# A change to a kernel

A Trainium2 kernel in raw Bass. Each change is traced through the code before it is run; then its result is given, and at the end why.

## The inputs

From the reference program:

~~~python
D_MODEL = 1024
BATCH = 1
SEQ = 128
DEPTH = 1
DEC_BATCH = 1
DEC_SEQ = 512
PAST_LEN = 128
GRID_W = 64
M_HEADS = 8
M_DK = 64
M_DV = 128
M_WIDTH = M_HEADS * M_DV
CHUNK = 64
A_HEADS = 16
KV_HEADS = 4
GROUP = A_HEADS // KV_HEADS
HEAD_DIM = 64
A_WIDTH = A_HEADS * HEAD_DIM
ROPE_THETA = 10000.0
Q_BLOCK = 128
D_FF = 2816
N_MOD = 9
EPS = 1e-6
MIX_SIZES = (M_HEADS * M_DK, M_HEADS * M_DK, M_WIDTH, M_WIDTH, 4 * M_HEADS,
             A_WIDTH, KV_HEADS * HEAD_DIM, KV_HEADS * HEAD_DIM, 2 * D_MODEL)
D_PROJ = sum(MIX_SIZES)
kernel_name = "hybrid_mlstm_gqa_flow_step"
_drawn_inputs = setup_inputs
def setup_inputs(seed: int = 0) -> dict:
    key = jax.random.key(seed)
    ks = jax.random.split(key, 24)
    nrm = jax.random.normal
    f_bias_base = jnp.stack([jnp.zeros((M_HEADS,)), jnp.linspace(3.0, 6.0, M_HEADS)])
    return {
        "x_prompt": nrm(ks[0], (BATCH, SEQ, D_MODEL), jnp.float32),
        "x_sample": nrm(ks[1], (DEC_BATCH, DEC_SEQ, D_MODEL), jnp.float32),
        "c": nrm(ks[2], (DEC_BATCH, D_MODEL), jnp.float32),
        "cache_k": nrm(ks[3], (DEC_BATCH, DEPTH, PAST_LEN, KV_HEADS, HEAD_DIM), jnp.float32),
        "cache_v": nrm(ks[4], (DEC_BATCH, DEPTH, PAST_LEN, KV_HEADS, HEAD_DIM), jnp.float32),
        "state_C": 0.5 * nrm(ks[5], (DEC_BATCH, DEPTH, 2, M_HEADS, M_DK, M_DV), jnp.float32),
        "state_n": 0.5 * nrm(ks[6], (DEC_BATCH, DEPTH, 2, M_HEADS, M_DK), jnp.float32),
        "state_m": 0.5 * nrm(ks[7], (DEC_BATCH, DEPTH, 2, M_HEADS), jnp.float32),
        "c_ctx": nrm(ks[8], (D_MODEL,), jnp.float32),
        "w_mod": 0.5 * D_MODEL ** -0.5 * nrm(ks[9], (DEPTH, D_MODEL, N_MOD * D_MODEL), jnp.float32),
        "b_mod": 0.02 * nrm(ks[10], (DEPTH, N_MOD * D_MODEL), jnp.float32),
        "norm_pre": 1.0 + 0.05 * nrm(ks[11], (DEPTH, 3, D_MODEL), jnp.float32),
        "norm_post": 1.0 + 0.05 * nrm(ks[12], (DEPTH, 3, D_MODEL), jnp.float32),
        "ffn_w_in": D_MODEL ** -0.5 * nrm(ks[13], (DEPTH, 2, D_MODEL, 2 * D_FF), jnp.float32),
        "ffn_w_out": D_FF ** -0.5 * nrm(ks[14], (DEPTH, 2, D_FF, D_MODEL), jnp.float32),
        "w_in_mix": D_MODEL ** -0.5 * nrm(ks[15], (DEPTH, D_MODEL, D_PROJ), jnp.float32),
        "mlstm_gate_bias": f_bias_base + 0.1 * nrm(ks[16], (DEPTH, 2, 2, M_HEADS), jnp.float32),
        "mlstm_norm": 1.0 + 0.05 * nrm(ks[17], (DEPTH, M_WIDTH), jnp.float32),
        "qk_norm": 1.0 + 0.05 * nrm(ks[18], (DEPTH, 2, HEAD_DIM), jnp.float32),
        "w_branch_m": M_WIDTH ** -0.5 * nrm(ks[19], (DEPTH, M_WIDTH, D_MODEL), jnp.float32),
        "w_branch_a": A_WIDTH ** -0.5 * nrm(ks[20], (DEPTH, A_WIDTH, D_MODEL), jnp.float32),
        "w_out": D_MODEL ** -0.5 * nrm(ks[21], (DEPTH, D_MODEL, D_MODEL), jnp.float32),
    }
def setup_inputs(seed=0):
    import zlib
    import numpy as np
    out = dict(_drawn_inputs(seed))
    spreads = {}
    factors = {'cache_k': 4.358,
     'cache_v': 3.71,
     'state_C': 4.986,
     'state_n': 8.0,
     'state_m': 8.0,
     'norm_post': 2.973,
     'mlstm_norm': 4.148}
    for name, (base, spread) in spreads.items():
        noise = np.random.default_rng([zlib.crc32(name.encode()), seed]).standard_normal(out[name].shape)
        drawn = base * np.exp(spread * noise) if base else spread * noise
        out[name] = __import__('jax').numpy.asarray(drawn.astype(out[name].dtype))
    for name, factor in factors.items():
        out[name] = (out[name] * factor).astype(out[name].dtype)
    return out
~~~

## The kernel

This version passes the check below. Parts that the changes do not touch are left out, as marked.

~~~python
from contextlib import ExitStack
import numpy as np
import concourse.bass as bass
from concourse import mybir
F32 = mybir.dt.float32
F32R = mybir.dt.float32r
ALU = mybir.AluOpType
ACT = mybir.ActivationFunctionType
AX = mybir.AxisListType
P = 128
D = 1024
KC = D // P
TP, TS = 128, 512
N = TP + TS
# ... lines 15 to 17 left out
NT = N // P
HALF = N // 2
DH = D // 2
# ... lines 21 to 43 left out
GROUPS = ((0, slice(0, TP)), (1, slice(TP, N)))
# ... lines 45 to 49 left out
KH = KC // 2
HCOLS = (slice(0, HALF), slice(HALF, N))
OUT_BANKS = (((4, 5, 6, 0, 1), (2, 3, 4, 5, 6)), ((2, 3, 4, 5, 6), (0, 1, 7, 2, 3)))
ROW_TILES = (6, 8, 6)
TURNED = ((0, 1), (2, 3), (0, 1), (1, 3), (5, 7))
L_GATE, L_MQ, L_MK, L_MV, L_MO, L_GM, L_GA, L_AV, L_AK, L_AQ, L_BM, L_BA, L_OUT, L_END = np.cumsum(
# ... lines 56 to 58 left out
FFN_TILES = 2 * NJ + KC * 2 + ROW_TILES[0]
T_MIX = FFN_TILES
# ... lines 61 to 70 left out
AHEAD = 2
A_FILL = 4 * KC - AHEAD
A_READY = 3 * KC
SWAP = [(n + 16) % 32 for n in range(32)]
STATES = ((0, 0), (1, 0), (0, 1), (1, 4), (0, 2), (1, 3), (0, 3), (1, 2))
# ... lines 76 to 86 stand in the diff
        return [(f, j) for f in range(2) for j in range(nj)]
    pairs = [[(f, j + o) for f in range(2) for o in range(2)] for j in range(0, nj - 2, 2)]
    return [s for p in pairs for s in p] + [(f, nj - 2 + o) for o in range(2) for f in range(2)]
class Tile:
    def __init__(self, c, i=0):
        self.c, self.i = c, i
        self.raw, self.slot = c % RAWS, c % 2
        self.bank = 1 if T_ONE <= c < T_TWO else c % 2
        if c in (2, T_MIX + 2, T_MIX + 3, T_FFN1 + 2, T_FFN1 + 3):
            self.bank = 2 + c % 2
        self.n = 4 * i + c
        self.quad = i + c // 4
        self.pair = 2 * i + c // 2
    def plus(self, k):
        return Tile(self.c + k, self.i)
def build(nc, a):
    ctx = ExitStack()
    with ctx:
# ... lines 105 to 128 left out
        roots = place("roots", [P, 4])
# ... lines 130 to 159 left out
        y = at("y", [P, NT, D], F32, r1)
        y2 = at("y2", [P, NT, D], F32, h_at + KC * row)
        post_t = at("post_t", [P, D], F32, sq_at)
        post_t0 = at("post_t0", [P, D], F32, sa_at)
        junk = at("junk", [P, D], F32, sb_at)
        h_full = at("h_full", [P, KC, P], F32, sa_at)
        x_tok = at("x_tok", [P, NT, D], F32, x_at)
# ... lines 167 to 187 left out
        rows_w = [[[at(f"row_w{l}_{u}_{n}", [P, KC, P], F32R, row_home(l, u)[n]) for n in range(2)]
                   for u in range(nu)] for l, nu in enumerate((3, 5, 4))]
# ... lines 190 to 250 left out
        row_y = (y, y2, y2)
# ... lines 252 to 257 left out
        psum = ctx.enter_context(nc.psum_tensor("psum", [P, 8, 512], F32))
# ... lines 259 to 262 left out
        def row_out(c):
            return psum[:, 4 + 2 * (c % 2):6 + 2 * (c % 2), :]
        def by_halves(v):
            return v.rearrange("p (f n) -> p f n", f=2)
# ... lines 267 to 275 left out
        def row_weights(l, u, base):
            if l == 2:
                if u == 0:
                    return whi[(base + 1) % 2], wlo[(base + 1) % 2]
                return (xhi[0], xlo[0]) if u == 5 else rows_w[2][u - 1]
            if u < 3:
                return ((xhi[0], xlo[0]), (xhi[1], xlo[1]), ow2)[u]
            if l == 1 and u == 3:
                return whi[base % 2], wlo[base % 2]
            return rows_w[l][(0, 1, 2)[u - 3] if l == 0 else (1, 0, 2, 3)[u - 4]]
# ... lines 286 to 295 left out
        def of_tokens(i):
            left, right = HCOLS
            if i in (0, 2, 5):
                ks, cols = ((slice(0, KH), left), None, (slice(KH, KC), left), None, None, (slice(KH, KC), right))[i]
# ... lines 300 to 329 left out
        tile_done = sem("tile_done")
        ev = [sem("ev0"), sem("ev1")]
# ... lines 332 to 346 left out
        out_done, row_done, y_ev = sem("out_done"), sem("row_done"), sem("y_ev")
        root_in, ry, rx = sem("root_in"), sem("ry"), sem("rx")
        post_turned, post_rows_in, post_kept = sem("post_turned"), sem("post_rows_in"), sem("post_kept")
        post_in, y_scaled = sem("post_in"), sem("y_scaled")
        xn_in, xn_t, h_sum, row_hi = sem("xn_in"), sem("xn_t"), sem("h_sum"), sem("row_hi")
        pre_t, pre_h, h_rdy = sem("pre_t"), sem("pre_h"), sem("h_rdy")
        pre_hi = sem("pre_hi")
        x_upd = sem("x_upd")
# ... lines 355 to 383 left out
        def _(sp):
# ... lines 385 to 413 left out
            def load_post(l):
                for g, to in enumerate((post_t0, post_t)):
                    src = a["post_keep"][l, :, g:g + 1, :].rearrange("k g p -> g k p").broadcast_to([P, KC, P])
                    sp.dma_start(to[:, :].rearrange("q (k p) -> q k p", k=KC), src).then_inc(post_in, 16)
            def ffn(f, base):
                it = 0
                j0 = 0
                for p, nj in enumerate(PHASES):
# ... lines 422 to 446 left out
                    elif f == 1 and p == 0:
                        load_in(0)
                        load_in(1)
                        sp.wait_ge(x_upd, 2 * NT)
                        sp.dma_start(a["x_keep"], x_tok[:, :, :].rearrange("p c d -> p (c d)")).then_inc(x_spill, 16)
# ... lines 452 to 459 left out
                    if f == 0 and p == 0:
                        sp.wait_ge(pre_t, KC)
                        sp.dma_start(x_tok[:, :, :].rearrange("p c d -> p (c d)"), a["x_tok"]).then_inc(x_back, 16)
# ... lines 463 to 467 left out
                    if p == 2:
                        last = Tile(base - 1)
                        sp.wait_ge(ev[last.slot], last.pair + 1)
                        load_post(2 * f)
                    if f == 1 and p == 2:
                        sp.wait_ge(tile_done, Tile(base - 1).n + 3)
                        sp.wait_ge(x_spill, 32)
                        sp.dma_start(x_tok[:, :, :].rearrange("p c d -> p (c d)"), a["x_keep"]).then_inc(x_back, 16)
# ... lines 476 to 479 left out
            def keep(i):
                t = Tile(T_MIX + L_MO + i)
                sp.wait_ge(ev[t.slot], t.pair + 1)
# ... lines 483 to 496 left out
            sp.wait_ge(x_upd, NT)
            sp.dma_start(a["x_keep"], x_tok[:, :, :].rearrange("p c d -> p (c d)")).then_inc(x_spill, 16)
# ... lines 499 to 544 left out
            sp.dma_start(x_tok[:, :, :].rearrange("p c d -> p (c d)"), a["x_keep"]).then_inc(x_back, 16)
            ffn(1, T_FFN1)
            xo = a["o_x"].rearrange("p (c d) -> p c d", c=NT)
            for n in range(NT + 1):
                c, cols = min(n, NT - 1), slice(0, D) if n < NT - 1 else slice((n - NT + 1) * DH, (n - NT + 2) * DH)
                sp.wait_ge(x_upd, 2 * NT + n + 1)
                sp.dma_start(xo[:, c, cols], x_tok[:, c, cols]).then_inc(out_st, 16)
            sp.wait_ge(out_st, 16 * (NT + 1))
        @block.tensor
        def _(pe):
            mm, tp = pe.matmul, pe.transpose
            def seven(g, n, base):
                gt, ut = pair_tiles(base, n)
                for i in range(7):
# ... lines 559 to 562 left out
                    if i == 0:
                        pe.wait_ge(ev[ut.slot], ut.pair - 1)
# ... lines 565 to 581 left out
            def project(t, nk, hi, lo, ready=None, first=0, ks=None, past=0, w=None):
                wh, wl = w or (whi[t.slot], wlo[t.slot])
                pe.wait_ge(raw_free, t.n + 1 + RAWS)
                pe.wait_ge(ev[t.slot], t.pair - past)
                if T_ONE <= t.c <= T_TWO:
                    before = t.plus(-1)
                    pe.wait_ge(ev[before.slot], before.pair + 1)
                for k in ks or range(nk):
                    if ready is not None:
                        pe.wait_ge(ready, first + k + 1)
                    for h in range(2):
                        cols = slice(h * HALF, (h + 1) * HALF)
                        out = half_out(t.bank, h)
                        mm(out, wh[:, k, :], hi[:, k, cols], start=(k == 0), stop=False)
                        mm(out, wh[:, k, :], lo[:, k, cols], start=False, stop=False)
                        last = mm(out, wl[:, k, :], hi[:, k, cols], start=False, stop=(k == nk - 1))
                if ks is None or ks.stop == nk:
# ... lines 599 to 602 left out
            def first_three():
                for step in range(KC + LAGS[-1]):
# ... lines 605 to 608 left out
                    for u, lag in enumerate(LAGS):
# ... lines 610 to 627 left out
            def turn_rows(l, c):
# ... lines 629 to 631 left out
                elif c == 4:
                    pe.wait_ge(y_ev, NT * (l + 1))
                for k in range(KC):
                    last = tp(turned_out(c, k), row_y[l][:, c, k * P:(k + 1) * P], ident)
                last.then_inc(xn_t, 1)
# ... lines 637 to 647 stand in the diff
                        before = Tile(base - 3)
# ... lines 649 to 655 stand in the diff
                            pe.wait_ge(raw_free, Tile(base + u).n + 1 + RAWS)
                        if c == 0 and f == 0:
                            pe.wait_ge(ready, first + j + 1)
                        if l < 2 and c >= 2 and n == 3:
                            turn_rows(l, c - 2)
                        out = row_out(c)[:, f, :]
                        mm(out, hi[:, j, tok], wh[:, o, :], start=(j == 0), stop=False)
                        mm(out, hi[:, j, tok], wl[:, o, :], start=False, stop=False)
# ... lines 664 to 670 stand in the diff
                wh, wl = wide(whi[t.slot]), wide(wlo[t.slot])
                pe.wait_ge(raw_free, t.n + 1 + RAWS)
                def evicted(c):
                    before = Tile(base + c)
                    pe.wait_ge(ev[before.slot], before.pair + 1)
# ... lines 676 to 685 left out
                def passes(c, o):
                    j, out = 2 * (v % 4) + o, psum[:, OUT_BANKS[f][half][c], :]
                    tok = slice(c * P, (c + 1) * P)
# ... lines 689 to 744 left out
            pe.sem_inc(tile_done, 2)
# ... lines 746 to 755 left out
            def first_four(l, base):
                pe.wait_ge(h_rdy, KC + NT * l + 3)
                for u in range(4):
                    t = Tile(base + u)
                    if u == 2:
                        pe.wait_ge(y_ev, NT * (l + 1))
# ... lines 762 to 772 left out
            def ffn(f, base):
                it, j0 = 0, 0
                for p, nj in enumerate(PHASES):
# ... lines 776 to 843 left out
            def mv_tile(v):
# ... lines 845 to 847 left out
                def bank_free(c):
                    if f == 0 and c in (0, 2):
                        before = t.plus(c // 2 - 2)
                        pe.wait_ge(ev[before.slot], before.pair + 1)
# ... lines 852 to 857 left out
                    elif f == 1 and c > 2:
                        before = t.plus((-4, -2)[c - 3])
                        pe.wait_ge(ev[before.slot], before.pair + 1)
# ... lines 861 to 878 left out
            def turn(jb):
                l = L_MK + jb if jb < 4 else L_AV + jb - 4
                t = Tile(T_MIX + l)
                pe.wait_ge(ev[t.slot], t.pair + 1)
# ... lines 883 to 916 left out
            for s, (d, c) in enumerate(STATES):
# ... lines 918 to 922 left out
                else:
                    before = Tile(T_MIX + L_MO - 1)
                    pe.wait_ge(ev[before.slot], before.pair + 1)
# ... lines 926 to 995 left out
            def qk_stats(n):
                t = Tile(T_MIX + L_AK + n)
                pe.wait_ge(ev[t.slot], t.pair + 1)
# ... lines 999 to 1080 left out
            def a_half(m, h, out, ks):
                t = Tile(T_MIX + L_BA + m)
                cols = HCOLS[h]
                for k in ks:
                    mm(out, whi[t.slot][:, k, :], m_hi[:, k, cols], start=(k == 0), stop=False)
                    mm(out, whi[t.slot][:, k, :], m_lo[:, k, cols], start=False, stop=False)
                    last = mm(out, wlo[t.slot][:, k, :], m_hi[:, k, cols], start=False, stop=(k == KC - 1))
# ... lines 1088 to 1090 left out
            def fill_a(f):
                m, part = f // 2, f % 2
                t = Tile(T_MIX + L_BA + m)
                if part == 0:
                    pe.wait_ge(raw_free, t.n + 1 + RAWS)
                    pe.wait_ge(ha_lo, A_READY)
                    if m == 0:
                        before = t.plus(-1)
                        pe.wait_ge(ev[before.slot], before.pair + 1)
# ... lines 1100 to 1104 left out
            def fill(f):
                m, h, part = f // 4, f // 2 % 2, f % 2
                t = Tile(T_MIX + L_BM + m)
                if part == 0:
                    if h == 0:
                        pe.wait_ge(raw_free, t.n + 1 + RAWS)
                        pe.wait_ge(mg_lo, KC)
                        if m >= 1:
                            before = t.plus(-1)
                            pe.wait_ge(ev[before.slot], before.pair + 1)
                    else:
                        pe.wait_ge(half_ev, m + 1)
                cols = slice(h * HALF, (h + 1) * HALF)
                out = psum[:, FILL_BANK, 0:HALF]
                for k in range(4 * part, 4 * part + 4):
                    mm(out, whi[t.slot][:, k, :], a_hi[:, k, cols], start=(k == 0), stop=False)
                    mm(out, whi[t.slot][:, k, :], a_lo[:, k, cols], start=False, stop=False)
                    last = mm(out, wlo[t.slot][:, k, :], a_hi[:, k, cols], start=False, stop=(k == KC - 1))
                if part == 1:
                    last.then_inc(tile_done if h else half_done, 1)
            for l in (L_BM - 2, L_BM - 1):
                t = Tile(T_MIX + l)
                pe.wait_ge(ev[t.slot], t.pair + 1)
# ... lines 1128 to 1153 left out
        def _(act):
            fn, copy = act.activation, act.copy
            def split(t, to=None, after=None):
                act.wait_ge(raw_in[t.raw], 16 * (t.quad + 1))
                act.wait_ge(tile_done, t.n + 1 if after is None else after)
                copy((to or whi[t.slot])[:, :, :], raw[t.raw][:, :, :]).then_inc(w_hi, 1)
# ... lines 1160 to 1175 left out
            def seven(g, n, base, first, last, rows_next):
# ... lines 1177 to 1180 left out
                def pair_high(m, before):
                    up = pair_tiles(base, m)[1]
                    act.wait_ge(ev[up.slot], up.pair + 1)
                    copy(g_hi[:, m, :], sb[before][:, :]).then_inc(g_hi_s, 1)
# ... lines 1185 to 1203 left out
                else:
                    t = Tile(base + 2 * n + 2)
                    act.wait_ge(prod_done, KEEP + 5 * g + 5)
                    split(t, row_weights(2, 0, t.c)[0] if rows_next else None, 0)
                if not last:
                    prod_high(g + 1, 2, n + 1, base)
                act.wait_ge(dve_sums, KEEP + 6 * g + 6)
# ... lines 1211 to 1218 stand in the diff
            def token_high(j):
                if j < 2:
                    act.wait_ge(tok_sum, KEEP + (3, 5)[j])
                else:
# ... lines 1223 to 1226 left out
            def inv_root(n):
                fn(halves(rb[:, :]), both(2), ACT.Ln, bias=epsc[:, 0:1]).then_inc(rb_ln, 1)
                act.wait_ge(rb_ln, n + 1)
                fn(rb[:, :], rb[:, :], ACT.Exp, scale=-0.5).then_inc(rb_ready, 1)
# ... lines 1231 to 1233 left out
            def root(l, c, src, slot, count, out, half=None):
                of = slice(0, D) if half is None else slice(half * DH, (half + 1) * DH)
                to = junk[:, of] if half is not None or l != 1 or slot else by_halves(junk[:, :])
# ... lines 1237 to 1239 left out
                if half == 0:
                    fn(sums[:, 4:5], one, ACT.Identity, bias=epsc[:, 0:1], scale=1.0 / D).then_inc(root_in, 1)
                    act.wait_ge(root_in, count + 2)
                    return
                bias = epsc[:, 0:1] if half is None else sums[:, 4:5]
                fn(one, one, ACT.Ln, bias=bias, scale=1.0 / D).then_inc(root_in, 1)
                act.wait_ge(root_in, count + 2)
                fn(roots[:, 2 * slot + c % 2:2 * slot + c % 2 + 1], one, ACT.Exp, scale=-0.5).then_inc(out, 1)
            def root_y(l, c, base):
                n = NT * l + c
                if l == 1:
                    act.wait_ge(*((row_done, (NT - 1) * l + c + 1) if c < NT - 1 else
                                  (tile_done, Tile(base + ROW_TILES[l] - 1).n + 3)))
                    root(l, c, row_out(c), 0, 4 * n, ry)
                else:
                    act.wait_ge(y_ev, n + 1)
                    root(l, c, row_y[l][:, c, :], 0, 4 * n if l == 0 else 4 * NT * 2 + 2 * c, ry)
            def normed(l, c):
                n = NT * l + c
                act.wait_ge(x_upd, n + 1)
                root(l, c, x_tok[:, c, :], 1, 4 * n + 2, rx)
            def next_high(l, c):
# ... lines 1262 to 1265 left out
                for k in range(KC):
                    last = fn(h_full[:, k, :], turned_out(c, k), ACT.Identity,
                              bias=mod[:, 3 * (l + 1) * KC + k, g:g + 1], scale=pre_s[:, l + 1, k, g:g + 1])
                last.then_inc(h_sum, 1)
                act.wait_ge(h_sum, n + 1)
                copy(stages[l + 1][0][:, :, c * P:(c + 1) * P], h_full[:, :, :]).then_inc(row_hi, 1)
            def border(l, base, nxt):
# ... lines 1273 to 1279 stand in the diff
                if l == 0:
                    first_split(0, ended)
                    first_split(1, ended)
                if l != 1:
# ... lines 1284 to 1305 left out
                for half in range(2):
                    act.wait_ge(y_ev, NT * l + c + half + 1)
                    root(l, c, y2[:, c, half * DH:(half + 1) * DH], 0, 4 * NT * 2 + 2 * c + 2 * half, ry, half)
# ... lines 1309 to 1311 left out
            def first_normed():
                take_rows(0)
                for k in range(KC):
# ... lines 1315 to 1318 left out
                    for g, cols in GROUPS:
                        last = fn(sb[k % 2][:, cols], xn[:, k, cols], ACT.Identity,
                                  bias=mod[:, k, g:g + 1], scale=pre_s[:, 0, k, g:g + 1])
# ... lines 1322 to 1344 left out
            def ffn(f, base):
                it, j0 = 0, 0
                for p, nj in enumerate(PHASES):
                    def tiles_in(i, past=0, peeled=False, mods=True, last=False, entry=False, start=False):
                        for u in range(4):
# ... lines 1350 to 1374 left out
                            if u % 2:
                                act.wait_ge(ev[t.slot], t.pair + 1)
# ... lines 1377 to 1399 left out
                    def take_out(half, cs=range(NT)):
                        for c in cs if p == 0 else ():
# ... lines 1402 to 1404 left out
                            one = copy(row_y[2 * f][:, c, half * DH:(half + 1) * DH], psum[:, OUT_BANKS[f][half][c], :])
# ... lines 1406 to 1427 left out
            def take_values(t, f):
                for n, c in enumerate(MV_LAST[f]):
# ... lines 1430 to 1437 left out
            for l in range(L_MO):
# ... lines 1439 to 1441 left out
                if l == L_GATE:
                    split(t.plus(4), None, t.n + 3)
                    act.wait_ge(ld_row, 32)
                    for q, dst in enumerate((gi, gf, gi, gf)):
                        last = fn(halves(dst[:, q // 2, :]), psum[32 * q:32 * q + H, 2 * t.slot:2 * t.slot + 2, 0:HALF],
                                  ACT.Identity, bias=gbias[:, q:q + 1])
                elif l < L_MK:
                    last = fn(halves(mq[:, l - L_MQ, :]), both(t.bank), ACT.Copy, scale=DK ** -0.5)
# ... lines 1450 to 1459 left out
                if l == L_GATE + 2:
                    act.wait_ge(row_d, 1)
                    fn(t1[:, :, :], t1[:, :, :], ACT.Exp, scale=-1.0).then_inc(row_a, 1)
# ... lines 1463 to 1465 left out
                if l == L_MK + 1:
# ... lines 1467 to 1470 left out
                    fn(gm[:, :, :], gm[:, :, :], ACT.Exp, scale=-1.0).then_inc(row_a, 1)
# ... lines 1472 to 1492 left out
            def squares(n):
# ... lines 1494 to 1498 left out
                fn(ss[:, n % 2, :], ss[:, n % 2, :], ACT.Ln, bias=epsc[:, 0:1], scale=1.0 / DV).then_inc(ss_in, 1)
                act.wait_ge(ss_in, 3 * n + 2)
                fn(ss[:, n % 2, :], ss[:, n % 2, :], ACT.Exp, scale=-0.5).then_inc(ss_in, 1)
            def store_hm(n):
# ... lines 1503 to 1506 left out
                for hh in range(2):
                    g = 2 * j + hh
                    last = fn(hm[:, g, c * P:(c + 1) * P], psum[:, 7, hh * P:(hh + 1) * P], ACT.Copy,
                              scale=vT[:, V_MN + g:V_MN + g + 1])
# ... lines 1511 to 1527 left out
            def inv_rms(e):
# ... lines 1529 to 1533 left out
                fn(rb[:, :], rb[:, :], ACT.Exp, scale=-0.5).then_inc(qk_rs, 1)
# ... lines 1535 to 1568 left out
            def high_ha(k):
                c, m = ORDER[k]
                act.wait_ge(ha_in, k + 1)
                if c:
                    fn(m_hi[:, m, c * P:(c + 1) * P], sq[1][:, 0:P], ACT.Copy, scale=0.5).then_inc(ha_hi, 1)
                else:
                    fn(m_hi[:, 4 * m:4 * m + 4, 0:P], sq[1][:, 0:4 * P].rearrange("p (j t) -> p j t", j=4),
                       ACT.Copy, scale=0.5).then_inc(ha_hi, 1)
            def exponentials(k, s):
# ... lines 1578 to 1584 left out
                else:
                    for j in range(4):
                        cols = slice(j * P, (j + 1) * P)
                        last = fn(sa[s][:, cols], flat(s)[:, cols], ACT.Exp, bias=amax4[:, s, j:j + 1],
                                  accum_out=asum4[:, s, j:j + 1])
                last.then_inc(aexp, 1)
            def gate_of(i):
                act.wait_ge(gate_in[i % KC], 16 * (i // KC + 1))
                fn(gate[i % KC][:, :], gate[i % KC][:, :], ACT.Tanh, scale=0.5).then_inc(gate_sg, 1)
# ... lines 1594 to 1616 left out
            for l in range(L_BA, L_OUT):
# ... lines 1618 to 1621 left out
                if l == L_OUT - 1:
# ... lines 1623 to 1626 left out
                    split(t.plus(4), row_weights(1, 3, T_MIX + L_OUT)[0], t.n + 2)
# ... lines 1628 to 1633 left out
            split(last_branch.plus(5), row_weights(1, 4, T_MIX + L_OUT)[0], last_branch.n + 3)
# ... lines 1635 to 1639 left out
        def _(dve):
            tt, ts, stt, copy = dve.tensor_tensor, dve.tensor_scalar, dve.scalar_tensor_tensor, dve.tensor_copy
            steps = [0]
            def step(ins):
                steps[0] += 1
                ins.then_inc(dv, 1)
                dve.wait_ge(dv, steps[0])
            def split(t, to=None):
                hi, lo = to or (whi[t.slot], wlo[t.slot])
                dve.wait_ge(w_hi, t.n + 1)
                tt(lo[:, :, :], raw[t.raw][:, :, :], hi[:, :, :].bitcast(F32), ALU.subtract).then_inc(raw_free, 1)
# ... lines 1651 to 1658 left out
            def weight_sum(g, n, base, j):
                gt, ut = pair_tiles(base, n)
                a1, a2 = raw[gt.raw], raw[ut.raw]
                up, down = slice(0, KH), slice(KH, KC)
# ... lines 1663 to 1674 left out
            def seven(g, n, base, first, last, rows_next, first_j):
# ... lines 1676 to 1679 left out
                def pair_product(m, which):
# ... lines 1681 to 1685 left out
                    dve.wait_ge(ev[g2.slot], g2.pair + 1)
                    dve.wait_ge(dve_sums, KEEP + 6 * gg + 4)
                    tt(sb[which][:, :], sb[which][:, :], sa[which][:, :], ALU.mult).then_inc(ev[u2.slot], 1)
# ... lines 1689 to 1704 left out
                dve.wait_ge(ev[ut.slot], ut.pair - 1)
# ... lines 1706 to 1723 left out
                else:
                    split(Tile(base + 2 * n + 2), row_weights(2, 0, base + 2 * n + 2) if rows_next else None)
                dve.wait_ge(tile_done, gt.n + 3)
                dve.wait_ge(dve_sums, KEEP + 6 * g + 5)
                tt(sa[s][:, right], bank_c, sa[s][:, right], ALU.add).then_inc(dve_sums, 1)
                if not last:
                    prod_low(g + 1, 2, n + 1, base)
# ... lines 1731 to 1738 stand in the diff
                    pair_low(n, s)
            def token_sums(first, last):
                def of_h(h, ks, cols):
                    return h[:, ks, cols].bitcast(F32)
                left, right = HCOLS
                up, down = slice(0, KH), slice(KH, KC)
# ... lines 1745 to 1760 left out
            def top_sums(first, last):
                def of_h(h, ks, cols):
                    return h[:, ks, cols].bitcast(F32)
                left, right = HCOLS
                up, down = slice(0, KH), slice(KH, KC)
# ... lines 1766 to 1788 left out
            def times_root(k):
                tt(xn[:, k, :], x[:, k, :], rb[:, :], ALU.mult).then_inc(pre_t, 1)
            def first_mod(c):
# ... lines 1792 to 1796 left out
                stt(pre_s[:, 0, c, :], mod[:, KC + c, :], 1.0, vT[:, V_PRE + c:V_PRE + c + 1].broadcast_to([P, 2]),
                    ALU.add, ALU.mult).then_inc(mod_ready, 1)
# ... lines 1799 to 1824 left out
            def border(l, base, nxt):
                hi, lo = stages[l + 1] if l < 2 else (None, None)
                def done_row(c):
                    if c < NT - 1:
                        dve.wait_ge(row_done, (NT - 1) * l + c + 1)
                    else:
                        done(Tile(base + ROW_TILES[l] - 1))
# ... lines 1832 to 1840 stand in the diff
                    dve.wait_ge(ry, NT * l + c + 1)
                    if l == 1:
                        stt(by_halves(ys), row_out(c), by, by_halves(scales[:, :]), ALU.mult, ALU.mult).then_inc(y_ev, 1)
# ... lines 1844 to 1853 stand in the diff
                def next_low(c):
                    tok = slice(c * P, (c + 1) * P)
                    dve.wait_ge(row_hi, NT * l + c + 1)
# ... lines 1857 to 1863 stand in the diff
                    first_split(1)
                dve.wait_ge(x_back, 16 * (l + 1))
                for c in range(NT if l < 2 else NT - 1):
                    if l == 1 and c == NT - 1:
                        first_split(2)
                        first_split(3)
# ... lines 1870 to 1876 stand in the diff
                    elif l < 2:
                        next_low(c - 1)
                    if l < 2:
                        normed(c)
                if l < 2:
                    for s in range(2):
                        dve.sem_inc(ev[s], ROW_TILES[l] // 2)
                    next_low(NT - 1)
                    return
                c = NT - 1
# ... lines 1887 to 1894 stand in the diff
                                     for c in (0, 32))
                    tt(out.rearrange("r (h w) -> r h w", h=H), first, second, ALU.add).then_inc(sel_in, 1)
                dve.memset(ones_h8[:, :], 1.0).then_inc(sel_in, 1)
            def per_group(col):
                return vT[:, col:col + KC].rearrange("p (k o) -> p k o", o=1).broadcast_to([P, KC, 2])
            def scales(l, which):
                if which == "pre":
                    step(stt(pre_s[:, l, :, :], mod[:, (3 * l + 1) * KC:(3 * l + 2) * KC, :], 1.0,
                             per_group(V_PRE + l * KC), ALU.add, ALU.mult))
                else:
                    stt(post_s[:, l, :, :], mod[:, (3 * l + 2) * KC:(3 * l + 3) * KC, :], 0.5 if l != 1 else 1.0,
                        per_group(V_POST + l * KC), ALU.mult, ALU.mult).then_inc(post_ready, 1)
            def over_k(w, ks, done_mul, before):
                for k in ks:
                    for g in range(2):
                        acc, by = macc[:, g, :], silc[:, g, k:k + 1]
                        if k == 0:
                            last = ts(acc, w[:, k, :], by, None, ALU.mult)
                        else:
                            dve.wait_ge(done_mul, before + 2 * k + g - 1)
                            last = stt(acc, w[:, k, :], by, acc, ALU.mult, ALU.add)
# ... lines 1916 to 1947 left out
            dve.sem_inc(raw_free, RAWS)
# ... lines 1949 to 1955 left out
            ts(vT[:, V_QG:V_QG + 1], vT[:, V_QG:V_QG + 1], HD ** -0.5, None, ALU.mult).then_inc(v_ready, 1)
# ... lines 1957 to 1968 left out
            def later_scales():
                dve.wait_ge(mod_ev, KC + 1)
                for l in range(3):
                    scales(l, "post")
                scales(1, "pre")
                stt(pre_s[:, 2, :, :], mod[:, 7 * KC:8 * KC, :], 1.0, per_group(V_PRE + 2 * KC),
                    ALU.add, ALU.mult).then_inc(mod_ready, 1)
            def ffn(f, base):
                it = j0 = 0
                for p, nj in enumerate(PHASES):
                    def tiles_in(i, mods=True, past=0, peeled=False, last=False, entry=False, start=False):
                        for u in range(4):
# ... lines 1981 to 2019 left out
                            if u % 2:
                                g = t.plus(-1)
                                done(t)
                                dve.wait_ge(ev[g.slot], g.pair + 1)
                                tt(halves(sb[s][:, :]), halves(sa[s][:, :]), both(t.bank), ALU.mult).then_inc(ev[t.slot], 1)
# ... lines 2025 to 2060 left out
                    def take_out(half, cs):
                        for c in cs if p else ():
# ... lines 2063 to 2067 left out
                            ys = row_y[2 * f][:, c, half * DH:(half + 1) * DH]
# ... lines 2069 to 2110 left out
            def forget():
                t = Tile(T_MIX)
                dve.wait_ge(ev[t.slot], t.pair + 1)
# ... lines 2114 to 2118 left out
            def scans(part):
# ... lines 2120 to 2127 left out
                elif part == 1:
                    for d in range(2):
                        for g, cols in GROUPS:
                            if d:
                                cols = slice(cols.stop - 1, cols.start - 1 if cols.start else None, -1)
# ... lines 2133 to 2158 left out
            for l in range(L_MO):
# ... lines 2160 to 2167 left out
                if l == 4:
                    dve.wait_ge(tile_done, Tile(T_MIX + 3).n + 3)
                    dve.memset(vt[:, :, :, DV:DV + 1], 1.0).then_inc(ones_v, 1)
                    ts(nm_pair[:, :, :].rearrange("h d n -> h (d n)"), cst[0:H2, 0:2 * N], 0.0, None, ALU.mult).then_inc(nm_zero, 1)
                    ts(t_pair[:, :, :].rearrange("h d n -> h (d n)"), cst[0:H2, 0:2 * N], 0.0, None, ALU.mult).then_inc(nm_zero, 1)
# ... lines 2173 to 2187 left out
            for s in range(len(STATES) + 1):
                if s < len(STATES):
# ... lines 2190 to 2193 left out
                    tt(sa[s % 2][:, 0:H * DK].rearrange("p (h k) -> p h k", h=H),
                       mkt[:, c, :].rearrange("p (h k) -> p h k", h=H), w, ALU.mult).then_inc(kw_in, 1)
# ... lines 2196 to 2235 left out
            def outputs(n):
# ... lines 2237 to 2241 left out
                stt(den[:, :, :], dv_, -1.0, floor, ALU.mult, ALU.max).then_inc(den_s, 1)
# ... lines 2243 to 2256 left out
            def scale_hm(n):
                dve.wait_ge(ss_in, 3 * n + 3)
                r = ss[:, n % 2, :].rearrange("p (g o) -> p g o", o=1).broadcast_to([P, 2, DV])
                tt(hmt[:, n % 2, :, :], hmt[:, n % 2, :, :], r, ALU.mult).then_inc(hm_sc, 1)
# ... lines 2261 to 2273 left out
            def out_gate(m):
# ... lines 2275 to 2278 left out
                stt(hm[:, m, :], hm[:, m, :], 0.5, gate[m][:, :], ALU.mult, ALU.mult).then_inc(mg, 1)
                dve.wait_ge(mg, m + 1)
                dve.sem_inc(gate_used, 1)
# ... lines 2282 to 2284 left out
            def turn_halves(e):
# ... lines 2286 to 2288 left out
                dve.wait_ge(ev[t.slot], t.pair + 1)
                dve.stream_shuffle(sb[0][:, 0:TS], lat, SWAP).then_inc(rope, 1)
                dve.wait_ge(rope, e + 1)
                tt(lat, lat, cos, ALU.mult).then_inc(rope_c, 1)
                tt(sb[0][:, 0:TS], sb[0][:, 0:TS], sin, ALU.mult).then_inc(rope_c, 1)
# ... lines 2294 to 2297 left out
                tt(dst, dst, rb[:, :], ALU.mult).then_inc(rope_out, 1)
# ... lines 2299 to 2345 left out
            def divide(k):
                dve.wait_ge(ptb, k + 1)
                dve.wait_ge(pv, k + 1)
                if ORDER[k][0]:
                    tt(sq[1][:, 0:P], psum[:, T_LAST, 2 * P:3 * P], rq[:, 0:P], ALU.mult).then_inc(ha_in, 1)
                else:
                    dve.wait_ge(recip_in, ORDER[k][1] + 1)
                    tt(sq[1][:, 0:4 * P], psum[:, T_LAST, :], rq[:, :], ALU.mult).then_inc(ha_in, 1)
            def low_ha(k):
# ... lines 2355 to 2361 left out
                stt(m_lo[to], src, 0.5, m_hi[to].bitcast(F32), ALU.mult, ALU.subtract).then_inc(ha_lo, 1)
            def take_a(m):
                dve.wait_ge(gate_sg, KC + m + 1)
                dve.wait_ge(ba_done, m + 1)
                stt(sq[0][:, HALF:N], gate[m][:, HALF:N], 1.0, psum[:, FILL_BANK, 0:HALF],
                    ALU.add, ALU.mult).then_inc(ba_ev, 1)
                dve.wait_ge(ba_ev, m + 1)
                tt(yg[:, m, HALF:N], yg[:, m, HALF:N], sq[0][:, HALF:N], ALU.add).then_inc(ba_sum, 1)
            def take_fill(m, h):
# ... lines 2371 to 2376 left out
                cols = slice(h * HALF, (h + 1) * HALF)
                stt(yg[:, m, cols], gate[m][:, cols], 1.0, psum[:, FILL_BANK, 0:HALF],
                    ALU.add, ALU.mult).then_inc(ev[t.slot] if h else half_ev, 1)
                if h:
                    dve.wait_ge(ev[t.slot], t.pair + 1)
                    dve.sem_inc(gate_used, 1)
# ... lines 2383 to 2389 left out
            for k in range(PAIRS):
# ... lines 2391 to 2397 left out
                if k == 0:
                    dve.wait_ge(gate_sg, 1)
                    dve.wait_ge(half_ev, 1)
                    stt(yg[:, 0, 0:HALF], gate[0][:, 0:HALF], 1.0, yg[:, 0, 0:HALF], ALU.add, ALU.mult).then_inc(first_mul, 1)
# ... lines 2402 to 2414 left out
            for l in range(L_BA, L_OUT):
# ... lines 2416 to 2427 left out
                if m >= 2:
                    dve.wait_ge(y_sum, m - 1)
                    stt(halves(sb[m % 2][:, :]), halves(g[:, :]), 1.0, both(t.slot), ALU.add, ALU.mult).then_inc(ev[t.slot], 1)
                else:
                    stt(sb[m % 2][:, 0:HALF], g[:, 0:HALF], 1.0, half_out(t.slot, 0), ALU.add, ALU.mult).then_inc(ev[t.slot], 1)
                dve.wait_ge(ev[t.slot], t.pair + 1)
                dve.sem_inc(gate_used, 1)
                cols = slice(0, N if m >= 2 else HALF)
# ... lines 2436 to 2438 left out
                tt(yg[:, m, cols], yg[:, m, cols], sb[m % 2][:, cols], ALU.add).then_inc(y_sum, 1)
# ... lines 2440 to 2526 left out
~~~

## The check

Each version is built for the chip and then run in the instruction-level simulator with its race detector on. The run must end, and the outputs must be finite and agree with the reference within bounds. A version can fail by a data race, a semaphore race, a deadlock, NaN or inf, wrong values, a read of memory that it has not written, or a refusal by the build. The simulator fills memory that was never written with NaN and refuses most reads of bytes that still belong to an earlier tile.

## Change 1, to the kernel above

~~~diff
--- before.py
+++ after.py
@@ -76,11 +76,6 @@
 C_N = 5 * P + 2 * TS
 H2 = 32 + H
 V_PRE, V_POST, V_MN, V_CC, V_QG, V_KG, V_N = 72, 96, 120, 128, 144, 145, 146
-def row_order(l):
-    if l < 2:
-        return [(c, 0, 2 * ROW_TILES[l]) for c in range(NT)]
-    half = ROW_TILES[l]
-    return [(c, h * half, (h + 1) * half) for h in range(2) for c in range(2)] + [(c, 0, 2 * half) for c in range(2, NT)]
 def row_steps(l, c):
     nj = ROW_TILES[l]
     if l == 2 and c == NT - 1:
@@ -637,11 +632,8 @@
             def border(l, base, ready, first):
                 hi, lo = row_in[l]
                 nu = ROW_TILES[l]
-                for c, begin, end in row_order(l):
+                for c in range(NT):
                     steps, tok = row_steps(l, c), slice(c * P, (c + 1) * P)
-                    if l == 2 and c == 1 and begin == 0:
-                        before = Tile(base - 1)
-                        pe.wait_ge(ev[before.slot], before.pair + 1)
                     if c == 1 and l == 0:
                         pe.wait_ge(post_rows_in, 1)
                     elif c == 0 and l == 2:
@@ -649,7 +641,7 @@
                         pe.wait_ge(ev[before.slot], before.pair + 1)
                     elif c >= 2:
                         pe.wait_ge(y_ev, NT * l + c - 1)
-                    for n, (f, j) in list(enumerate(steps))[begin:end]:
+                    for n, (f, j) in enumerate(steps):
                         u, o = 2 * (j // 2) + f, j % 2
                         wh, wl = (wide(w) for w in row_weights(l, u, base))
                         if c == 0 and o == 0:
@@ -664,7 +656,7 @@
                         last = mm(out, lo[:, j, tok], wh[:, o, :], start=False, stop=(j == nu - 1))
                         if c == NT - 1 and o == 1:
                             last.then_inc(tile_done, 1)
-                    if c < NT - 1 and end == len(steps):
+                    if c < NT - 1:
                         last.then_inc(row_done, 1)
             def out_tile(f, p, v, base, ready, first):
                 half, t = v // 4, Tile(base + v)
@@ -1211,8 +1203,7 @@
                 fn(sa[s][:, right], sa[s][:, right], ACT.Silu).then_inc(act_kept, 1)
                 if last:
                     if rows_next:
-                        for u in range(1, 3):
-                            split(Tile(base + 2 * n + 2 + u), row_weights(2, u, base + 2 * n + 2)[0], 0)
+                        split(Tile(base + 2 * n + 3), row_weights(2, 1, base + 2 * n + 2)[0], 0)
                     else:
                         split(Tile(base + 2 * n + 3), None, ut.n + 3)
                     pair_high(n, s)
@@ -1273,7 +1264,7 @@
                 def first_split(u, after):
                     split(Tile(nxt + u), first_weights(l, u, nxt)[0], after)
                 ended = Tile(base - 1).n + 3
-                for u in range((3, 5, 3)[l], ROW_TILES[l]):
+                for u in range((3, 5, 2)[l], ROW_TILES[l]):
                     if l == 1 and u == 6:
                         act.wait_ge(yl, KC)
                     split(Tile(base + u), row_weights(l, u, base)[0], ended)
@@ -1731,8 +1722,7 @@
                     weight_sum(g + 1, n + 1, base, 3)
                 else:
                     if rows_next:
-                        for u in range(1, 3):
-                            split(Tile(base + 2 * n + 2 + u), row_weights(2, u, base + 2 * n + 2))
+                        split(Tile(base + 2 * n + 3), row_weights(2, 1, base + 2 * n + 2))
                     pair_product(n, s)
                     if not rows_next:
                         split(Tile(base + 2 * n + 3))
@@ -1832,9 +1822,8 @@
                 def take(c, of=slice(0, 2)):
                     ys = by_halves(row_y[l][:, c, :])[:, of, :]
                     tt(ys, ys, row_out(c)[:, of, :], ALU.add).then_inc(y_ev, 1)
-                def scale(c, half=None):
-                    cols = slice(0, D) if half is None else slice(half * DH, (half + 1) * DH)
-                    ys = row_y[l][:, c, cols]
+                def scale(c):
+                    ys = row_y[l][:, c, :]
                     by = roots[:, c % 2:c % 2 + 1]
                     dve.wait_ge(post_in, 32 * (l + 1))
                     scales = post_t if c else post_t0
@@ -1844,10 +1833,26 @@
                         dve.wait_ge(y_ev, NT * l + c + 1)
                         dve.sem_inc(y_scaled, 1)
                     else:
-                        stt(ys, ys, by, scales[:, cols], ALU.mult, ALU.mult).then_inc(y_scaled, 1)
-                        dve.wait_ge(y_scaled, NT * l + c + 1 + int(half == 1))
+                        stt(ys, ys, by, scales[:, :], ALU.mult, ALU.mult).then_inc(y_scaled, 1)
+                        dve.wait_ge(y_scaled, NT * l + c + 1)
+                    xs = x_tok[:, c, :]
+                    tt(xs, xs, ys, ALU.add).then_inc(x_upd, 1)
+                def weigh_last(half=None):
+                    c, cols = NT - 1, slice(0, D) if half is None else slice(half * DH, (half + 1) * DH)
+                    dve.wait_ge(post_in, 32 * (l + 1))
+                    ws = row_y[l][:, 0, cols]
+                    if l == 0:
+                        dve.wait_ge(row_hi, NT * l + 1)
+                    if l == 2:
+                        dve.wait_ge(x_upd, 2 * NT + 1)
+                    dve.wait_ge(y_ev, NT * l + c + 1 + int(half == 1))
+                    tt(ws, row_y[l][:, c, cols], post_t[:, cols], ALU.mult).then_inc(y_scaled, 1)
+                def add_last(half=None):
+                    c, cols = NT - 1, slice(0, D) if half is None else slice(half * DH, (half + 1) * DH)
                     xs = x_tok[:, c, cols]
-                    tt(xs, xs, ys, ALU.add).then_inc(x_upd, 1)
+                    dve.wait_ge(ry, NT * l + c + 1)
+                    dve.wait_ge(y_scaled, NT * l + c + 1 + int(half == 1))
+                    stt(xs, row_y[l][:, 0, cols], roots[:, c % 2:c % 2 + 1], xs, ALU.mult, ALU.add).then_inc(x_upd, 1)
                 def normed(c):
                     dve.wait_ge(rx, NT * l + c + 1)
                     ts(row_y[l][:, c, :], x_tok[:, c, :], roots[:, 2 + c % 2:3 + c % 2], None, ALU.mult).then_inc(xn_in, 1)
@@ -1857,7 +1862,7 @@
                     tt(lo[:, :, tok], h_full[:, :, :], hi[:, :, tok].bitcast(F32), ALU.subtract).then_inc(h_rdy, 1)
                 def first_split(u):
                     split(Tile(nxt + u), first_weights(l, u, nxt))
-                for u in range((3, 5, 3)[l], ROW_TILES[l]):
+                for u in range((3, 5, 2)[l], ROW_TILES[l]):
                     split(Tile(base + u), row_weights(l, u, base))
                 if l == 0:
                     first_split(0)
@@ -1870,7 +1875,11 @@
                     if l != 1:
                         done_row(c)
                         take(c)
-                    scale(c)
+                    if c == NT - 1 and l == 0:
+                        weigh_last()
+                        add_last()
+                    else:
+                        scale(c)
                     if l < 2 and c == 0:
                         first_split((2, 0)[l])
                         first_split((3, 1)[l])
@@ -1887,8 +1896,9 @@
                 for half in range(2):
                     done(Tile(base + ROW_TILES[l] // 2 * (half + 1) - 1))
                     take(c, slice(half, half + 1))
+                    weigh_last(half)
                 for half in range(2):
-                    scale(c, half)
+                    add_last(half)
             def select_rows():
                 for out, w in ((sels[:, 0:H * P], P), (sels[:, H * P:], DK)):
                     first, second = (ident[0:H2, c:c + H].rearrange("r (h o) -> r h o", o=1).broadcast_to([H2, H, w])
~~~

### Trace

1. The hunks, in order.
   - `row_order` is deleted.
   - PE `border`: each c runs all its steps, the l=2 wait on `ev` of `Tile(base - 1)` goes, and `row_done` is incremented for every c<4.
   - ACT `seven`, last pair with `rows_next`: only tile u=1 is split. The ACT `border` range starts at 2 for l=2.
   - DVE `seven` and DVE `border` get the same move of u=2.
   - DVE `scale` loses its half form. `weigh_last` and `add_last` are added; they use row 0 of `row_y[l]` as scratch, with `post_t`, `roots`, `y_scaled` and `x_upd`.
   - The l=0, c=4 row and the l=2 tail use the two new functions.

2. PE order. For l=0 and 1 the old list was one full range per c, so nothing changes. For l=2, `ROW_TILES[2]`=6 gives 12 steps. The old order was c0 steps 0–5, c1 steps 0–5, c0 steps 6–11, c1 steps 6–11, then c2 and on. The new order is c0 with 12 steps, then c1 with 12. Each bank pair still sees `start` at j=0 and `stop` at j=5 for each f, in separate banks 4/5 (c even) and 6/7 (c odd). `row_done` had one increment per c<4 at the end of a row, in order 0,1,2,3; it still does.

3. Does the removed wait leave banks 6 and 7 open? It made PE wait for the product of the last pair before the first c=1 matmul. Now c=0 must finish first. At c=0 and o=0, PE executes `pe.wait_ge(raw_free, Tile(base + u).n + 1 + RAWS)` for u=0..5, and u=2 arrives at step (0,2).
   - The increment for u=2 now comes from the DVE `border`. That split first waits `w_hi` for `t.n + 1`, and ACT makes this increment in its own `border`.
   - ACT `border` stands after `pair_high(n, s)`, which waits `ev[up.slot]` at `up.pair + 1`, the very increment that the removed line waited for.
   - The chain is DVE product, `ev`, ACT, `w_hi`, DVE split, `raw_free`, PE. It also covers the earlier ACT reads of the banks and the DVE `bank_c` read. Banks 6 and 7 are first written after all of it.

4. Banks 4 and 5 at c=0 keep `before = Tile(base - 3)` and its `ev` wait. At c=2 PE waits `y_ev`≥11 (`take(0)`), at c=3 `y_ev`≥12, at c=4 `y_ev`≥13. These values are unchanged.

5. Can moving u=2 cause a cycle? The ACT `border` split waits `tile_done`≥`Tile(base-1).n + 3`. PE gives that with the last gate/up tile, before its own `border`. It waits `raw_in` for base+2, a load ordered ahead of base+3 to base+5. DVE then waits `w_hi`. PE stands at (0,2) meanwhile, and neither ACT nor DVE needs `row_done` before these splits. In `seven`, the split of `base + 2*n + 3` is u=1 of the next base, with home `row_weights(2, 1, ...)` = `rows_w[2][0]`. The `border` call gives u=2 `rows_w[2][1]`, the same home as before. The sequence of splits remains base, +1, +2, ..., +5 on both engines, so the counting in `w_hi` and `raw_free` holds. PE looks up the same `row_weights(l, u, base)`. The later split can only write its home later than the passing version did.

6. Are the `ready` waits reachable? At c=0, f=0 PE waits for `first + j + 1`. The last come from `pair_low`, which on DVE precedes `border`. No wait there points back to row outputs.

7. l=0, c=4: `done_row(4)`, `take(4)` brings `y_ev` to 5, then `weigh_last()`. It waits `post_in`≥32, `row_hi`≥1 and `y_ev`≥5, then writes `y[:,0,:]` from row 4 times `post_t`. Who still reads row 0?
   - `normed(0)` wrote it, and PE `turn_rows(0, 0)` reads it and increments `xn_t`. ACT `next_high(0)` reads the turned banks and increments `row_hi`. The first wait inside `next_high` is left out, but h_full is useless without the turned data.
   - DVE at c=3 has already run `next_low(2)` with `row_hi`≥3, so the new wait cannot hang.
   - ACT read row 0 for its root before `ry`≥1, which `scale(0)` waited for. The row-0 consumers are finished.

8. Does `weigh_last` disturb row 4? ACT reads `y[:,4,:]` for the root while DVE reads it too: two reads. Row 4 is next written by `normed(4)`, after `rx`≥5, which follows `x_upd`≥5. The `junk` output of the root lies at `sb_at`, and `post_t` at `sq_at`. Row 0 is no part of either.

9. Counts for l=0. `y_scaled`: `scale(0..3)` gives 4 and `weigh_last` gives 5. `add_last` waits `ry`≥5 and `y_scaled`≥5, then raises `x_upd` to 5. The totals match the old ones. `y_scaled` now reaches 5 before `add_last` reads row 0; any other waiter on `y_scaled` is in left-out lines. The last read of `post_t` still precedes that increment.

10. l=2 tail. `y_ev` stands at 14 after `take(3)`. `take(4, half 0)` makes 15, and `weigh_last(0)` waits for 10+4+1+0=15. The second take makes 16, and `weigh_last(1)` waits for 16. `y_scaled` goes 14→15→16; `add_last(0)` wants 15, `add_last(1)` wants 16. All increments are on the one DVE queue, which the Trainium skill's tensor-engine page calls strict FIFO, so no foreign increment can meet a wait.

11. Scratch row `y2[:,0,:]` at l=2: `scale(0)` read it in its add, which raised `x_upd` to 11, and `weigh_last` waits `x_upd`≥2·5+1=11. ACT finished its root on row 0 before `ry`≥11. PE turns no rows at l=2. The two halves are disjoint columns.

12. Is the root complete in `add_last(0)`? ACT does half 0 with no `ry` increment, then half 1 raises `ry` to 15 after the Exp into column 0. `add_last` waits 15. Column 0 was last read by `scale(2)`, whose `y_scaled`≥13 wait precedes `take(4)`, and ACT starts on row 4 only at `y_ev`≥15. ACT waits only on `y_ev` there, so `weigh_last` blocks nobody.

13. `x_upd` ends at 15 and 16. SP stores wait 11..16, half 0 at 15 and half 1 at 16, matching the column slices.

14. Values and operands. Old: (y·root·post)+x. New: (y·post)·root+x, different only in rounding. `post_t` is right for c=4, as `scales = post_t if c` had it. The `stt` takes SBUF [P,cols] tensors and a [P,1] root, all from partition 0. `scale` without a half still serves l=1, where `ys` is a full row for `by_halves`.

15. Weighing: the riskiest access is the first c=1 matmul of l=2 into banks 6/7 without its own wait; the `raw_free` wait for u=2 closes it through ACT's `act.wait_ge(ev[up.slot], up.pair + 1)`. The second is the scratch write to row 0, closed by `row_hi`≥1 and `x_upd`≥11. The remaining doubt lies in unprinted waiters on `y_scaled` and unprinted users of `row_order`. The forecast is a pass.

Verdict before the run: it passes the check (chance of passing: 88 in 100).

### Result

The version passed the check.

## Why change 1 passed

A near version failed with a data race:

~~~text
PsumBankConflict: PSUM bank conflict (core 0): DVE READ(psum) and the earlier PE WRITE(psum) both use PSUM bank 4, partitions 0-31, and nothing orders them: the earlier instruction is PE instruction #7763 and engine DVE is only synchronized with PE instructions through #7730.
Prior Instruction I-8749 :  PE Matmult out=[dt.float32@psum_set+2048:[[4096, 128], [1, 512]]] in=[dt.float32r@row_w1_2_0_128_set+512:[[1024, 128], [1, 512]], dt.float32r@a_lo_214_set+4992:[[5120, 128], [1, 128]]] start_tensor_calc=False stop_tensor_calc=True tile_size=(128, 128) tile_position=(0, 0)  update:S[tile_done]++1
[cut]
~~~

From that version to this one:

~~~diff
--- before.py
+++ after.py
@@ -1842,15 +1842,10 @@
                     dve.wait_ge(post_in, 32 * (l + 1))
                     ws = row_y[l][:, 0, cols]
-                    if l < 2 and half is None:
+                    if l == 0:
                         dve.wait_ge(row_hi, NT * l + 1)
                     if l == 2:
                         dve.wait_ge(x_upd, 2 * NT + 1)
-                    if l == 1:
-                        tt(by_halves(ws), row_out(c), by_halves(post_t[:, :]), ALU.mult).then_inc(y_ev, 1)
-                        dve.wait_ge(y_ev, NT * l + c + 1)
-                        dve.sem_inc(y_scaled, 1)
-                    else:
-                        dve.wait_ge(y_ev, NT * l + c + 1 + int(half == 1))
-                        tt(ws, row_y[l][:, c, cols], post_t[:, cols], ALU.mult).then_inc(y_scaled, 1)
+                    dve.wait_ge(y_ev, NT * l + c + 1 + int(half == 1))
+                    tt(ws, row_y[l][:, c, cols], post_t[:, cols], ALU.mult).then_inc(y_scaled, 1)
                 def add_last(half=None):
                     c, cols = NT - 1, slice(0, D) if half is None else slice(half * DH, (half + 1) * DH)
@@ -1881,5 +1876,5 @@
                         done_row(c)
                         take(c)
-                    if c == NT - 1:
+                    if c == NT - 1 and l == 0:
                         weigh_last()
                         add_last()
~~~

The easiest place to break is row 4 of l=1. `take(4)` is skipped there, and DVE reads `row_out(4)`, banks 4 and 5, straight from PSUM. In this version `if c == NT - 1 and l == 0` keeps that row in `scale(c)`, where `dve.wait_ge(ry, NT * l + c + 1)` waits for 10. ACT raises `ry` to 10 only after `root_y` waited for `tile_done` at `Tile(base + ROW_TILES[l] - 1).n + 3`, so PE has finished.

The near version sent this row to `weigh_last`, whose `tt(by_halves(ws), row_out(c), ...)` came before the `ry` wait for row 4 and had no `tile_done` wait for that row; `done_row` runs only for `l != 1`. The message fits. `psum_set+2048` is 4·512, bank 4. `a_lo` offset 4992 is 7·640+512, so j=7 of row 4. `row_w1_2_0` belongs to l=1. DVE knew PE only through #7730, not #7763.

The rule, stated by the message and the PSUM skill page, is that two engines must be ordered on a shared bank and 32-partition quadrant.

The deleted PE wait for banks 6 and 7 is replaced. PE needs the u=2 split, ACT makes its high half after `act.wait_ge(ev[up.slot], up.pair + 1)`, and all of row 0 precedes row 1. Scratch row 0 is guarded by `row_hi` at 1 and `x_upd` at 11.

The trace in hindsight. The forecast was right. Step 3 decided it, with steps 7 and 11 for the scratch row. Step 12 is false in "ACT waits only on `y_ev` there": `root` also has `act.wait_ge(root_in, count + 2)`. That counter is raised by ACT itself, so nothing blocks. Step 14 notes that `scale` "still serves l=1", but no step traced the `ry` to `tile_done` chain that the near version lost. Step 5 (load order of tile base+2), step 6 (the `ready` signals) and step 7 (the first wait of `next_high`) rested on left-out lines. The pass settles the doubts about other `y_scaled` waiters and `row_order` users in the simulator; it settles nothing about the chip.

To carry over. When a DVE product is moved ahead of the wait for its per-row root, check for each layer whether that wait was also the only order behind the PE writes, above all where the operand is read from PSUM directly.
